# A change to a kernel

A Trainium2 kernel in raw Bass for eight cores. Each change is traced through the code before it is run; then its result is given, and at the end why.

## The inputs

From the reference program:

~~~python
D_MODEL = 1024
BATCH = 4
SEQ = 8192
DEPTH = 1
GRID_W = 64
CTX_LEN = 256
HEAD_DIM = 64
N_HEADS_DIFF = 8
N_HEADS_NA = 8
DIFF_QK_WIDTH = N_HEADS_DIFF * 2 * HEAD_DIM
DIFF_V_WIDTH = N_HEADS_DIFF * 2 * HEAD_DIM
NA_WIDTH = N_HEADS_NA * HEAD_DIM
IN_WIDTH = 2 * DIFF_QK_WIDTH + DIFF_V_WIDTH + 3 * NA_WIDTH + 2 * D_MODEL
NA_KH = 8
NA_KW = 16
Q_BLOCK = 128
ROPE_BASE = 10000.0
N_GROUPS = 4
EXPERTS_PER_GROUP = 8
N_EXPERTS = N_GROUPS * EXPERTS_PER_GROUP
TOP_K_IN_GROUP = 2
EXPERT_HIDDEN = 512
NORM_EPS = 1e-6
kernel_name = "hybrid_diffattn_natten_hmoe_block"
def setup_inputs(seed: int = 0) -> dict:
    key = jax.random.key(seed)
    ks = jax.random.split(key, 32)
    f32 = jnp.float32
    L, D = DEPTH, D_MODEL
    def nrm(k, shape, scale):
        return jax.random.normal(k, shape, f32) * scale
    def gain(k, shape):
        return 1.0 + 0.02 * jax.random.normal(k, shape, f32)
    return {
        "x": nrm(ks[0], (BATCH, SEQ, D), 1.0),
        "c": nrm(ks[1], (BATCH, D), 1.0),
        "ctx": nrm(ks[2], (BATCH, CTX_LEN, D), 1.0),
        "c_ctx": nrm(ks[3], (D,), 1.0),
        "w_ada": nrm(ks[4], (L, D, 6 * D), 0.5 * D ** -0.5),
        "b_ada": nrm(ks[5], (L, 6 * D), 0.02),
        "norm1_w": gain(ks[6], (L, D)),
        "norm2_w": gain(ks[7], (L, D)),
        "w_in": nrm(ks[8], (L, D, IN_WIDTH), D ** -0.5),
        "q_norm_a": gain(ks[9], (L, HEAD_DIM)),
        "k_norm_a": gain(ks[10], (L, HEAD_DIM)),
        "lambda_q1": nrm(ks[11], (L, HEAD_DIM), 0.1),
        "lambda_k1": nrm(ks[12], (L, HEAD_DIM), 0.1),
        "lambda_q2": nrm(ks[13], (L, HEAD_DIM), 0.1),
        "lambda_k2": nrm(ks[14], (L, HEAD_DIM), 0.1),
        "subln_a": gain(ks[15], (L, 2 * HEAD_DIM)),
        "q_norm_b": gain(ks[16], (L, HEAD_DIM)),
        "k_norm_b": gain(ks[17], (L, HEAD_DIM)),
        "na_rel_bias": nrm(ks[18], (L, N_HEADS_NA, 2 * NA_KH - 1, 2 * NA_KW - 1), 0.1),
        "w_branch_a": nrm(ks[19], (L, DIFF_V_WIDTH, D), DIFF_V_WIDTH ** -0.5),
        "w_branch_b": nrm(ks[20], (L, NA_WIDTH, D), NA_WIDTH ** -0.5),
        "w_out": nrm(ks[21], (L, D, D), D ** -0.5),
        "w_router_group": nrm(ks[22], (L, D, N_GROUPS), D ** -0.5),
        "b_router_group": nrm(ks[23], (L, N_GROUPS), 0.01),
        "w_router_expert": nrm(ks[24], (L, N_GROUPS, D, EXPERTS_PER_GROUP), D ** -0.5),
        "b_router_expert": nrm(ks[25], (L, N_GROUPS, EXPERTS_PER_GROUP), 0.01),
        "w_expert_gate": nrm(ks[26], (L, N_EXPERTS, D, EXPERT_HIDDEN), D ** -0.5),
        "w_expert_up": nrm(ks[27], (L, N_EXPERTS, D, EXPERT_HIDDEN), D ** -0.5),
        "w_expert_down": nrm(ks[28], (L, N_EXPERTS, EXPERT_HIDDEN, D), EXPERT_HIDDEN ** -0.5),
    }
~~~

## The kernel

This version passes the check below. Parts that the changes do not touch are left out, as marked.

~~~python
import contextlib
import numpy as np
import concourse.bass as bass
import concourse.mybir as mybir
from concourse.bass_utils import run_bass_kernel_spmd
F32 = mybir.dt.float32
BF16 = mybir.dt.bfloat16
I32 = mybir.dt.int32
AF = mybir.ActivationFunctionType
ALU = mybir.AluOpType
AX = mybir.AxisListType
D = 1024
NT = 8192
NOWN = 4096
NCTX = 256
NKA = NT + NCTX
NKB = 4608 + NCTX
# ... lines 18 to 22 left out
class Buf:
    __slots__ = ("name", "lw", "rd")
    def __init__(self, name=""):
        self.name = name
        self.lw = None
        self.rd = []
class Prog:
# ... lines 30 to 43 left out
    def _mksem(self, name):
        self.nsem += 1
        return self.stack.enter_context(self.nc.semaphore(f"{name}_{self.nsem}"))
# ... lines 47 to 49 left out
    def init_dma_pool(self, n, n_sw=8):
        for _ in range(n):
            self.dma_pool.append([self._mksem("dma"), 0])
        self.sw_pool = [[self._mksem("swdma"), 0] for _ in range(n_sw)]
        self.sw_i = 0
    def _dma_slot(self, eng):
        if eng == "pool":
            slot = self.sw_pool[self.sw_i % len(self.sw_pool)]
            self.sw_i += 1
        else:
            slot = self.dma_pool[self.dma_i % len(self.dma_pool)]
            self.dma_i += 1
        return slot
    def _wait(self, eng, h):
        if h is None:
            return
        sem, val, _ = h
# ... lines 67 to 71 left out
        self.q[eng].append(lambda e, sem=sem, val=val: e.wait_ge(sem, val))
# ... lines 73 to 92 left out
    def op(self, eng, fn, reads=(), writes=(), extra=(), inc=True):
        self._deps(eng, reads, writes, extra)
        self.ninstr += 1
        if not inc:
            self.q[eng].append(lambda e, fn=fn: fn(e))
            return None
        if self.cnt[eng] >= SEM_LIMIT:
            self._newsem(eng)
        self.cnt[eng] += 1
        sem = self.cur[eng]
        h = (sem, self.cnt[eng], eng)
        self.q[eng].append(lambda e, fn=fn, sem=sem: fn(e).then_inc(sem, 1))
        self._commit(h, reads, writes)
        return h
    def dma(self, eng, out, in_, reads=(), writes=(), extra=(), **kw):
        self._deps(eng, reads, writes, extra)
        slot = self._dma_slot(eng)
        if slot[1] > 0:
            self._wait(eng, (slot[0], slot[1], "dma"))
        if slot[1] >= SEM_LIMIT * 16:
            slot[0] = self._mksem("dma")
            slot[1] = 0
        sem = slot[0]
        slot[1] += 16
        h = (sem, slot[1], "dma")
        self.q[eng].append(lambda e, out=out, in_=in_, sem=sem, kw=kw:
                           e.dma_start(out=out, in_=in_, **kw).then_inc(sem, 16))
        self.ninstr += 1
        self._commit(h, reads, writes)
        return h
    def idma(self, fn, reads=(), writes=(), eng="pool"):
        self._deps(eng, reads, writes, ())
        slot = self._dma_slot(eng)
        if slot[1] > 0:
            self._wait(eng, (slot[0], slot[1], "dma"))
        if slot[1] >= SEM_LIMIT * 16:
            slot[0] = self._mksem("dma")
            slot[1] = 0
        sem = slot[0]
        slot[1] += 16
        h = (sem, slot[1], "dma")
        self.q[eng].append(lambda e, fn=fn, sem=sem: fn(e).then_inc(sem, 16))
# ... lines 135 to 137 left out
    def wait_all_dma(self, eng="sync"):
        for slot in self.dma_pool + self.sw_pool:
            if slot[1] > 0:
                self._wait(eng, (slot[0], slot[1], "dma"))
# ... lines 142 to 157 left out
def build(debug=(), upto=99, opts=None):
    opts = opts or {}
    nc = bass.Bass("TRN2", target_bir_lowering=False)
    K = Ctx()
    K.nc = nc
    def din(name, shape, dt=F32):
        return nc.dram_tensor(name, list(shape), dt, kind="ExternalInput").ap()
    def dscr(name, shape, dt):
        kind = "ExternalOutput" if name in debug else "Internal"
        return nc.dram_tensor(name, list(shape), dt, kind=kind).ap()
    I = {}
    I["xall"] = din("xall", [NKA, D])
    I["xT"] = din("xT", [33, 128, 2048])
    I["cc"] = din("cc", [2, D])
    I["ropec"] = din("ropec", [NKA, 64])
    I["ropes"] = din("ropes", [NKA, 64])
    I["w_ada"] = din("w_ada", [D, 6 * D])
    I["b_ada"] = din("b_ada", [1, 6 * D])
    I["norm1_w"] = din("norm1_w", [1, D])
    I["norm2_w"] = din("norm2_w", [1, D])
    I["w_in"] = din("w_in", [D, INW])
# ... lines 179 to 185 stand in the diff
    I["w_router"] = din("w_router", [D, 36])
    I["b_router"] = din("b_router", [1, 36])
    I["w_expert_gate"] = din("w_expert_gate", [32, D, 512])
    I["w_expert_up"] = din("w_expert_up", [32, D, 512])
    I["w_expert_down"] = din("w_expert_down", [32, 512, D])
    out = nc.dram_tensor("out", [NOWN, D], F32, kind="ExternalOutput").ap()
    S = {}
    S["M"] = dscr("M", [2, 6 * D], F32)
    S["QTA"] = dscr("QTA", [8, 128, NOWN], BF16)
    S["KTA"] = dscr("KTA", [8, 128, NKA], BF16)
# ... lines 196 to 202 stand in the diff
    S["XMID"] = dscr("XMID", [NOWN, D], F32)
    S["HX2"] = dscr("HX2", [NOWN, D], BF16)
    S["Y"] = dscr("Y", [NSLOT * 128, D], F32)
    S["WG16"] = dscr("WG16", [32 * 128, 8 * 512], BF16)
    S["WU16"] = dscr("WU16", [32 * 128, 8 * 512], BF16)
    S["WD16"] = dscr("WD16", [32 * 128, 4 * D], BF16)
    K.I, K.S, K.out = I, S, out
    with contextlib.ExitStack() as gst:
        P = Prog(nc, gst)
        P.init_dma_pool(12)
        K.P = P
        K.ident = gst.enter_context(nc.sbuf_tensor("ident", [128, 128], F32))
        K.identb = gst.enter_context(nc.sbuf_tensor("identb", [128, 128], BF16))
        K.b_ident = Buf("ident")
        K.b_identb = Buf("identb")
# ... lines 218 to 221 left out
        P.op("pool", lambda e: e.tensor_copy(K.identb[:], K.ident[:]), reads=[K.b_ident], writes=[K.b_identb])
        K.ccT = gst.enter_context(nc.sbuf_tensor("ccT", [128, 8, 2], F32))
        K.b_ccT = Buf("ccT")
# ... lines 225 to 228 left out
        phase3(K)
# ... lines 230 to 232 left out
        K.ninstr = P.ninstr
# ... lines 234 to 236 left out
def phase1(K):
    nc, P, I, S = K.nc, K.P, K.I, K.S
    with contextlib.ExitStack() as st:
        sb = lambda n, s, d: st.enter_context(nc.sbuf_tensor(n, s, d))
        ps = lambda n, s, d: st.enter_context(nc.psum_tensor(n, s, d))
# ... lines 242 to 250 left out
        b_xT = [Buf() for _ in range(NXT)]
# ... lines 252 to 254 left out
        b_xt = [Buf() for _ in range(3)]
# ... lines 256 to 259 left out
        b_rc, b_rs = [Buf() for _ in range(3)], [Buf() for _ in range(3)]
# ... lines 261 to 268 left out
        dg = [sb(f"p1_dg{i}", [128, 2, 128], F32) for i in range(2)]
        b_dg = [Buf(), Buf()]
        sq = [sb(f"p1_sq{i}", [128, 8, 64], F32) for i in range(3)]
        b_sq = [Buf() for _ in range(3)]
        NU = 2
        ra = [sb(f"p1_ra{i}", [128, 16, 64], F32) for i in range(NU)]
        rb = [sb(f"p1_rb{i}", [128, 16, 64], F32) for i in range(NU)]
        na = [sb(f"p1_na{i}", [128, 8, 64], F32) for i in range(NU)]
        tn = [sb(f"p1_tn{i}", [128, 24 * 64], BF16) for i in range(NU)]
        ss8 = [sb(f"p1_ss8{i}", [128, 24], F32) for i in range(NU)]
        r8 = [sb(f"p1_r8{i}", [128, 24], F32) for i in range(NU)]
# ... lines 280 to 285 stand in the diff
        b_stB = {u: [Buf(), Buf()] for u in "KQ"}
        ones = sb("p1_ones", [128, 128], F32)
        nhalf = sb("p1_nhalf", [128, 24], F32)
        b_c = Buf()
        NPC = 5
        pc = [ps(f"p1_pc{i}", [128, 512], F32) for i in range(NPC)]
        b_pc = [Buf() for _ in range(NPC)]
        pRB = ps("p1_pRB", [128, 512], F32)
        b_pRB = Buf()
        pTb = [ps(f"p1_pTb{i}", [128, 8, 128], BF16) for i in range(2)]
        b_pTb = [Buf(), Buf()]
        cnt = {"pc": 0, "pTb": 0, "sq": 0, "vg": 0, "u": 0}
        groups = [(18 + j, "B") for j in range(14)] + [(32, "C")] + [(16, "B1"), (17, "B1")] + [(j, "A") for j in range(16)]
        NG = len(groups)
        chunks_of = {"B": [2, 3, 4, 5], "B1": [2, 3, 7, 4, 5, 8], "C": [2, 3, 7, 4, 5, 8], "A": [2, 3, 7, 4, 5, 8, 0, 1, 6]}
        def issue_x(g):
            if g >= NG:
                return
            G = groups[g][0]
            jr = g % 3
            for t in range(2):
                u0 = G * 256 + t * 128
                j = (2 * g + t) % 3
                P.dma("sync", xt[j][:], I["xall"][u0:u0 + 128, :], writes=[b_xt[j]])
# ... lines 310 to 353 left out
        for kc in range(8):
# ... lines 355 to 357 left out
        for c in range(8):
            pi = c % NPC
# ... lines 360 to 390 left out
        def N1b(g):
# ... lines 392 to 394 left out
            kind = groups[g][1]
# ... lines 396 to 401 left out
            for u in ("KQ" if kind == "A" else "K"):
                gn = "k_norm_a" if u == "K" else "q_norm_a"
                P.op("dve", lambda e, u=u, gn=gn: e.tensor_tensor(out=cg[u][d][:], in0=rc[jr][:], in1=gains[gn][:].unsqueeze(1).to_broadcast([128, 2, 64]), op=ALU.mult),
                     reads=[b_rc[jr], b_gain[gn]], writes=[b_cg[u][d]])
                P.op("dve", lambda e, u=u, gn=gn: e.tensor_tensor(out=sg[u][d][:], in0=rs_[jr][:], in1=gsw[gn][:].unsqueeze(1).to_broadcast([128, 2, 64]), op=ALU.mult),
                     reads=[b_rs[jr], b_gsw[gn]], writes=[b_sg[u][d]])
        def N2(g):
# ... lines 409 to 411 left out
            G, kind = groups[g]
            m = 1 if kind == "C" else 0
            P.op("dve", lambda e: e.tensor_tensor(out=xT[j][:], in0=xT[j][:], in1=pRB[:, 0:256].unsqueeze(1).to_broadcast([128, 8, 256]), op=ALU.mult),
                 reads=[b_xT[j], b_pRB], writes=[b_xT[j]])
            for kc in range(8):
                P.op("act", lambda e, kc=kc: e.activation(out=hxT[d][:, kc, :], in_=xT[j][:, kc, :], func=AF.Identity,
                                                          scale=gm[:, m, kc:kc + 1], bias=shm[:, m, kc:kc + 1]),
                     reads=[b_xT[j], b_gm], writes=[b_hxT[d]])
            if kind == "A":
                P.dma("sync", S["HXT"][G], hxT[d][:].rearrange("p k t -> p (k t)"), reads=[b_hxT[d]])
        units = {}
        def chunk(i, c):
            g, t = i // 2, i % 2
            d = g % 2
            G, kind = groups[g]
            u0 = G * 256 + t * 128
            pi = cnt["pc"] % NPC
            cnt["pc"] += 1
            for kc in range(8):
# ... lines 431 to 445 stand in the diff
                units[(i, u)] = cnt["u"] % NU
                cnt["u"] += 1
            k = units[(i, u)]
            q = cnt["sq"] % 3
            cnt["sq"] += 1
            p3 = pc[pi][:].rearrange("p (h c) -> p h c", c=64)
            P.op("act", lambda e: e.activation(out=sq[q][:], in_=p3, func=AF.Square), reads=[b_pc[pi]], writes=[b_sq[q], b_pc[pi]])
            if c in (6, 7):
                gn = "k_norm_b" if u == "K" else "q_norm_b"
                P.op("dve", lambda e: e.tensor_tensor(out=na[k][:], in0=p3, in1=gains[gn][:].unsqueeze(1).to_broadcast([128, 8, 64]), op=ALU.mult),
                     reads=[b_pc[pi], b_gain[gn]], writes=[b_na[k]])
                s0 = 16
            else:
                s0 = 8 * (c % 2)
                P.op("dve", lambda e: e.tensor_tensor(out=ra[k][:, s0:s0 + 8, :], in0=p3, in1=cg[u][d][:, t:t + 1, :].to_broadcast([128, 8, 64]), op=ALU.mult),
                     reads=[b_pc[pi], b_cg[u][d]], writes=[b_ra[k]])
                p5 = pc[pi][:].rearrange("p (h x y f) -> p h x y f", x=2, y=2, f=16)
                r5 = rb[k][:, s0:s0 + 8, :].rearrange("p h (x y f) -> p h x y f", x=2, y=2)
                s5 = sg[u][d][:, t, :].rearrange("p (x y f) -> p x y f", x=2, y=2)
                for y in range(2):
                    P.op("dve", lambda e, y=y: e.tensor_tensor(out=r5[:, :, :, y, :], in0=p5[:, :, :, 1 - y, :],
                                                               in1=s5[:, :, y, :].unsqueeze(1).to_broadcast([128, 8, 2, 16]), op=ALU.mult),
                         reads=[b_pc[pi], b_sg[u][d]], writes=[b_rb[k]])
            P.op("dve", lambda e: e.tensor_reduce(out=ss8[k][:, s0:s0 + 8], in_=sq[q][:], axis=AX.X, op=ALU.add),
                 reads=[b_sq[q]], writes=[b_ss8[k]])
        def fin1(i, u):
            k = units[(i, u)]
            n = 16 if groups[i // 2][1] == "B" else 24
            P.op("dve", lambda e: e.tensor_scalar(out=ss8[k][:, 0:n], in0=ss8[k][:, 0:n], scalar1=1.0 / 64, scalar2=EPS,
                                                  op0=ALU.mult, op1=ALU.add), reads=[b_ss8[k]], writes=[b_ss8[k]])
            P.op("pool", lambda e: e.tensor_tensor(out=r8[k][:, 0:n], in0=ss8[k][:, 0:n], in1=nhalf[:, 0:n], op=ALU.pow),
                 reads=[b_ss8[k], b_c], writes=[b_r8[k]])
        def fin2(i, u):
            k = units[(i, u)]
            n = 16 if groups[i // 2][1] == "B" else 24
            t3 = tn[k][:].rearrange("p (a b) -> p a b", b=64)
            P.op("dve", lambda e: e.tensor_tensor(out=ra[k][:], in0=ra[k][:], in1=rb[k][:], op=ALU.add), reads=[b_ra[k], b_rb[k]], writes=[b_ra[k]])
            P.op("dve", lambda e: e.tensor_tensor(out=t3[:, 0:16, :], in0=ra[k][:], in1=r8[k][:, 0:16].unsqueeze(2).to_broadcast([128, 16, 64]), op=ALU.mult),
                 reads=[b_ra[k], b_r8[k]], writes=[b_tn[k]])
            if n == 24:
                P.op("dve", lambda e: e.tensor_tensor(out=t3[:, 16:24, :], in0=na[k][:], in1=r8[k][:, 16:24].unsqueeze(2).to_broadcast([128, 8, 64]), op=ALU.mult),
                     reads=[b_na[k], b_r8[k]], writes=[b_tn[k]])
        def fin3(i, u):
            k = units[(i, u)]
            g, t = i // 2, i % 2
            G, kind = groups[g]
            d = g % 2
            for (nt, off, stg, b_stg) in ([(8, 0, stA[u][d], b_stA[u][d])] + ([] if kind == "B" else [(4, 8, stB[u][d], b_stB[u][d])])):
                qi = cnt["pTb"] % 2
                cnt["pTb"] += 1
                for jj in range(nt):
                    P.op("pe", lambda e, jj=jj, off=off, qi=qi: e.transpose(pTb[qi][:, jj, :], tn[k][:, (off + jj) * 128:(off + jj + 1) * 128], K.identb[:]),
                         reads=[b_tn[k], K.b_identb], writes=[b_pTb[qi]], inc=(jj == nt - 1))
                P.op("act", lambda e, nt=nt, qi=qi, stg=stg: e.copy(out=stg[:, :, t * 128:(t + 1) * 128], in_=pTb[qi][:, 0:nt, :]),
                     reads=[b_pTb[qi]], writes=[b_stg])
            if t == 1:
                g0 = G * 256
                A_, B_ = ("KTA", "KTB") if u == "K" else ("QTA", "QTB")
                P.dma("sync", S[A_][:, :, g0:g0 + 256].rearrange("h p t -> p h t"), stA[u][d][:], reads=[b_stA[u][d]])
                if kind != "B":
                    gb0 = g0 if kind != "C" else 4608 + (g0 - NT)
                    P.dma("sync", S[B_][:, :, gb0:gb0 + 256].rearrange("h p t -> p h t"), stB[u][d][:], reads=[b_stB[u][d]])
# ... lines 508 to 521 left out
        for g in range(NG):
            kind = groups[g][1]
# ... lines 524 to 547 left out
def phase2(K, heads=range(8), qblocks=range(8), precast=True):
    nc, P, I, S = K.nc, K.P, K.I, K.S
    NKT = NKA // 128
    with contextlib.ExitStack() as st:
        sb = lambda n, s, d: st.enter_context(nc.sbuf_tensor(n, s, d))
        ps = lambda n, s, d: st.enter_context(nc.psum_tensor(n, s, d))
        KT = [sb(f"p2_KT{i}", [128, NKA], BF16) for i in range(2)]
        QT = [sb(f"p2_QT{i}", [128, NOWN], BF16) for i in range(2)]
        V = [sb(f"p2_V{i}", [128, NKT, 130], BF16) for i in range(2)]
        b_KT, b_QT, b_V = [Buf(), Buf()], [Buf(), Buf()], [Buf(), Buf()]
# ... lines 558 to 581 left out
        pS = [ps(f"p2_pS{i}", [128, 1024], F32) for i in range(2)]
        b_pS = [Buf(), Buf()]
        pO = [ps(f"p2_pO{i}", [128, 512], F32) for i in range(3)]
        b_pO = Buf()
        pTr = ps("p2_pTr", [128, 8, 128], BF16)
        b_pTr = Buf()
        NPT = 3
        pt = [sb(f"p2_pt{i}", [128, 1024], BF16) for i in range(NPT)]
        b_pt = [Buf() for _ in range(NPT)]
        def acc(j):
            return pO[j // 3][:, (j % 3) * 129:(j % 3) * 129 + 129]
        osb = [sb(f"p2_osb{i}", [128, 8, 129], F32) for i in range(2)]
        b_osb = [Buf(), Buf()]
        rz = sb("p2_rz", [128, 8], F32)
        b_rz = Buf()
# ... lines 597 to 605 left out
        onb = [sb(f"p2_on{i}", [128, 4, 128], BF16) for i in range(2)]
        b_on = [Buf(), Buf()]
        oT = [sb(f"p2_oT{i}", [128, 512], BF16) for i in range(2)]
        b_oT = [Buf(), Buf()]
        def load_head(h, par):
            P.dma("sync", KT[par][:], S["KTA"][h], writes=[b_KT[par]])
            P.dma("sync", QT[par][:], S["QTA"][h], writes=[b_QT[par]])
            vv = S["VA"][:, h * 128:(h + 1) * 128].rearrange("(kt p) d -> p kt d", p=128)
# ... lines 614 to 617 left out
        its = [(hi, h, qb, kt) for hi, h in enumerate(heads) for qb in qblocks for kt in range(NKT)]
        def emit_S(n):
            if n >= len(its):
                return
            hi, h, qb, kt = its[n]
            par = hi % 2
            sp = n % 2
            P.op("pe", lambda e: e.matmul(pS[sp][:, 0:512], lhsT=KT[par][0:64, kt * 128:(kt + 1) * 128],
                                          rhs=QT[par][0:64, qb * 512:(qb + 1) * 512], start=True, stop=True, tile_position=(0, 0)),
                 reads=[b_KT[par], b_QT[par]], writes=[b_pS[sp]], inc=False)
            P.op("pe", lambda e: e.matmul(pS[sp][:, 512:1024], lhsT=KT[par][64:128, kt * 128:(kt + 1) * 128],
                                          rhs=QT[par][64:128, qb * 512:(qb + 1) * 512], start=True, stop=True, tile_position=(64, 0)),
                 reads=[b_KT[par], b_QT[par]], writes=[b_pS[sp]])
        def fin_part1(oi):
            ob3 = osb[oi]
            P.op("dve", lambda e: e.tensor_copy(ob3[:, 0:3, :], pO[0][:, 0:387].rearrange("p (a b) -> p a b", b=129)), reads=[b_pO], writes=[b_osb[oi]])
            P.op("dve", lambda e: e.tensor_copy(ob3[:, 3:6, :], pO[1][:, 0:387].rearrange("p (a b) -> p a b", b=129)), reads=[b_pO], writes=[b_osb[oi]])
            P.op("dve", lambda e: e.tensor_copy(ob3[:, 6:8, :], pO[2][:, 0:258].rearrange("p (a b) -> p a b", b=129)), reads=[b_pO], writes=[b_osb[oi]])
            P.op("dve", lambda e: e.reciprocal(out=rz[:].unsqueeze(2), in_=ob3[:, :, 128:129]), reads=[b_osb[oi]], writes=[b_rz])
            P.op("dve", lambda e: e.tensor_scalar(out=rz[:, 4:8], in0=rz[:, 4:8], scalar1=lam[:, 0:1], scalar2=None, op0=ALU.mult),
                 reads=[b_rz, b_lam], writes=[b_rz])
            P.op("dve", lambda e: e.tensor_tensor(out=o2s[:], in0=ob3[:, 4:8, 0:128], in1=rz[:, 4:8].unsqueeze(2).to_broadcast([128, 4, 128]), op=ALU.mult),
                 reads=[b_osb[oi], b_rz], writes=[b_f])
            P.op("dve", lambda e: e.tensor_tensor(out=o1s[:], in0=ob3[:, 0:4, 0:128], in1=rz[:, 0:4].unsqueeze(2).to_broadcast([128, 4, 128]), op=ALU.mult),
                 reads=[b_osb[oi], b_rz], writes=[b_f])
            P.op("dve", lambda e: e.tensor_tensor(out=o1s[:], in0=o1s[:], in1=o2s[:], op=ALU.subtract), reads=[b_f], writes=[b_f])
            P.op("dve", lambda e: e.tensor_tensor(out=osq[:], in0=o1s[:], in1=o1s[:], op=ALU.mult), reads=[b_f], writes=[b_f])
            P.op("dve", lambda e: e.tensor_reduce(out=oss[:], in_=osq[:], axis=AX.X, op=ALU.add), reads=[b_f], writes=[b_oss])
            P.op("dve", lambda e: e.tensor_scalar(out=oss[:], in0=oss[:], scalar1=1.0 / 128, scalar2=EPS, op0=ALU.mult, op1=ALU.add),
                 reads=[b_oss], writes=[b_oss])
            P.op("pool", lambda e: e.tensor_tensor(out=ors[:], in0=oss[:], in1=nhalf4[:], op=ALU.pow), reads=[b_oss, b_nhalf], writes=[b_ors])
            P.op("dve", lambda e: e.tensor_tensor(out=o1s[:], in0=o1s[:], in1=ors[:].unsqueeze(2).to_broadcast([128, 4, 128]), op=ALU.mult),
                 reads=[b_f, b_ors], writes=[b_f])
            P.op("dve", lambda e: e.tensor_tensor(out=onb[oi][:], in0=o1s[:], in1=gsub[:].unsqueeze(1).to_broadcast([128, 4, 128]), op=ALU.mult),
                 reads=[b_f, b_gsub], writes=[b_on[oi]])
        def fin_part2(h, qb, oi):
            for qi in range(4):
                P.op("pe", lambda e, qi=qi: e.transpose(pTr[:, qi, :], onb[oi][:, qi, :], K.identb[:]),
                     reads=[b_on[oi], K.b_identb], writes=[b_pTr], inc=(qi == 3))
            P.op("dve", lambda e: e.tensor_copy(oT[oi][:].rearrange("p (a b) -> p a b", b=128), pTr[:, 0:4, :]),
                 reads=[b_pTr], writes=[b_oT[oi]])
            P.dma("sync", S["OAT"][h][:, qb * 512:(qb + 1) * 512], oT[oi][:], reads=[b_oT[oi]])
# ... lines 660 to 682 left out
        def ada_step(c, kt):
            d, c0 = c % 2, 2048 + c * 256
# ... lines 685 to 698 left out
        fin = 0
        pending = None
        ucast = 0
        for n, (hi, h, qb, kt) in enumerate(its):
            par = hi % 2
            if qb == qblocks[0] and kt == 0 and hi + 1 < len(heads):
                load_head(heads[hi + 1], (hi + 1) % 2)
            sp = n % 2
            pi = n % NPT
            P.op("act", lambda e, sp=sp, pi=pi: e.activation(out=pt[pi][:], in_=pS[sp][:], func=AF.Exp, scale=0.125),
                 reads=[b_pS[sp]], writes=[b_pt[pi]])
            emit_S(n + 2)
            for j in range(8):
                half, qi = j // 4, j % 4
                P.op("pe", lambda e, j=j, half=half, qi=qi, pi=pi, par=par, kt=kt: e.matmul(
                    acc(j), lhsT=pt[pi][:, half * 512 + qi * 128: half * 512 + (qi + 1) * 128], rhs=V[par][:, kt, 0:129],
                    start=(kt == 0 and j % 3 == 0), stop=(kt == NKT - 1), skip_group_check=True),
                     reads=[b_pt[pi], b_V[par]], writes=[b_pO], inc=(j == 7))
            if 1 <= hi * 8 + qb <= 16:
                ada_step(hi * 8 + qb - 1, kt)
            if kt == 20 and pending is not None:
                fin_part2(*pending)
                pending = None
            if n % 43 == 5 and ucast < len(units):
                emit_cast(ucast)
                ucast += 1
            if kt == NKT - 1:
                if pending is not None:
                    fin_part2(*pending)
                oi = fin % 2
                fin += 1
                fin_part1(oi)
                pending = (h, qb, oi)
        if pending is not None:
            fin_part2(*pending)
        while ucast < len(units):
# ... lines 735 to 901 stand in the diff
LANE = NSLOT // NLANE
def phase4(K):
    nc = K.nc
    with contextlib.ExitStack() as st:
        K.RT = st.enter_context(nc.sbuf_tensor("r_RT", [128, 32, 66], F32))
        K.b_RT = Buf("RT")
        phase4a(K)
        K.P.flush()
        phase4s(K)
def phase4a(K):
    nc, P, I, S = K.nc, K.P, K.I, K.S
    RT, b_RT = K.RT, K.b_RT
    with contextlib.ExitStack() as st:
        sb = lambda n, s, d: st.enter_context(nc.sbuf_tensor(n, s, d))
        ps = lambda n, s, d: st.enter_context(nc.psum_tensor(n, s, d))
# ... lines 917 to 922 left out
        b_Wga, b_Wgb, b_Wa, b_Wb, b_Wo = [[Buf() for _ in range(8)] for _ in range(5)]
# ... lines 924 to 988 left out
        hb = [sb(f"p4_hb{i}", [128, D], BF16) for i in range(2)]
# ... lines 990 to 1017 left out
        def part2(t):
            b, q, d = t // 4, t % 4, t % 2
            yd = b % 2
            u0 = t * 128
# ... lines 1022 to 1034 left out
        def part2b(t):
            d = t % 2
            u0 = t * 128
# ... lines 1038 to 1110 left out
        def V(fn, eng="dve"):
# ... lines 1112 to 1135 left out
def phase4s(K):
    nc, P, I, S = K.nc, K.P, K.I, K.S
    RT, b_RT = K.RT, K.b_RT
    IOA = bass.IndirectOffsetOnAxis
    with contextlib.ExitStack() as st:
        sb = lambda n, s, d: st.enter_context(nc.sbuf_tensor(n, s, d))
        ps = lambda n, s, d: st.enter_context(nc.psum_tensor(n, s, d))
# ... lines 1143 to 1202 left out
        R, b_R = cs[1 - a], b_cs[1 - a]
        G = sb("r_G", [128, 32, 32], F32)
# ... lines 1205 to 1207 left out
        pad = [sb(f"r_pad{i}", [128, 32], F32) for i in range(2)]
# ... lines 1209 to 1225 left out
        same = sb("r_same", [128, NSLOT], F32)
# ... lines 1227 to 1328 left out
        py = [ptflat, pwflat]
# ... lines 1330 to 1385 left out
        def issue_c(j):
# ... lines 1387 to 1389 left out
            P.idma(lambda e: e.indirect_dma_start(out=y1[d], out_offset=None, in_=S["Y"], in_offset=IOA(ap=posi[:, 32 + j:33 + j], axis=0),
# ... lines 1391 to 1406 left out
def _rope_tables(half):
    u = np.arange(NT)
    l = u // 64
    w = u % 64
    r = l if half == 0 else 127 - l
    pos = np.stack([r, w], axis=-1).astype(np.float32)
    inv_freq = (np.float32(10000.0) ** (-np.arange(16, dtype=np.float32) / np.float32(16))).astype(np.float32)
    ang = (pos[:, :, None] * inv_freq).astype(np.float32)
    cos = np.cos(ang).astype(np.float32)
    sin = np.sin(ang).astype(np.float32)
    C = np.ones((NKA, 2, 2, 16), np.float32)
    Sg = np.zeros((NKA, 2, 2, 16), np.float32)
    C[:NT, :, 0, :] = cos
    C[:NT, :, 1, :] = cos
    Sg[:NT, :, 0, :] = -sin
    Sg[:NT, :, 1, :] = sin
# ... lines 1423 to 1447 stand in the diff
    if half == 1:
        xb = xb.reshape(128, 64, D)[::-1].reshape(NT, D)
    xall = np.ascontiguousarray(np.concatenate([xb, np.asarray(inp["ctx"][b])], axis=0))
    C, Sg = _rope_tables(half)
    m = {
        "xall": xall,
        "xT": np.ascontiguousarray(xall.reshape(33, 256, 8, 128).transpose(0, 3, 2, 1)).reshape(33, 128, 2048),
        "cc": np.ascontiguousarray(np.stack([np.asarray(inp["c"][b]), np.asarray(inp["c_ctx"])], axis=0)),
        "ropec": C, "ropes": Sg,
        "w_ada": np.asarray(inp["w_ada"][0]), "b_ada": np.asarray(inp["b_ada"][0]).reshape(1, -1),
        "norm1_w": np.asarray(inp["norm1_w"][0]).reshape(1, -1), "norm2_w": np.asarray(inp["norm2_w"][0]).reshape(1, -1),
        "w_in": np.asarray(inp["w_in"][0]),
        "subln_a": np.asarray(inp["subln_a"][0]).reshape(1, -1),
        "nabias": _na_bias_tables(np.asarray(inp["na_rel_bias"][0]), half),
        "w_branch_a": np.asarray(inp["w_branch_a"][0]), "w_branch_b": np.asarray(inp["w_branch_b"][0]),
        "w_out": np.asarray(inp["w_out"][0]),
        "w_router": np.ascontiguousarray(np.concatenate(
            [np.asarray(inp["w_router_group"][0])] + [np.asarray(inp["w_router_expert"][0][g]) for g in range(4)], axis=1)),
        "b_router": np.concatenate([np.asarray(inp["b_router_group"][0]).reshape(-1),
                                    np.asarray(inp["b_router_expert"][0]).reshape(-1)]).reshape(1, 36),
        "w_expert_gate": np.asarray(inp["w_expert_gate"][0]), "w_expert_up": np.asarray(inp["w_expert_up"][0]),
        "w_expert_down": np.asarray(inp["w_expert_down"][0]),
    }
    for n in ("q_norm_a", "k_norm_a", "lambda_q1", "lambda_k1", "lambda_q2", "lambda_k2", "q_norm_b", "k_norm_b"):
        m[n] = np.asarray(inp[n][0]).reshape(1, -1)
    return {k: np.ascontiguousarray(v, dtype=np.float32) for k, v in m.items()}
def kernel(**inputs):
    nc, _ = build()
    in_maps = [prep_core_inputs(c, inputs) for c in range(8)]
    res = run_bass_kernel_spmd(nc, in_maps, core_ids=list(range(8)))
    outp = np.empty((4, NT, D), np.float32)
    for c in range(8):
        b, half = c // 2, c % 2
# ... lines 1481 to 1486 left out
~~~

## The check

Each version is built for the chip and then run in the instruction-level simulator with its race detector on. The run must end, and the outputs must be finite and agree with the reference within bounds. A version can fail by a data race, a semaphore race, a deadlock, NaN or inf, wrong values, a read of memory that it has not written, or a refusal by the build. The simulator fills memory that was never written with NaN and refuses most reads of bytes that still belong to an earlier tile.

## Change 1, to the kernel above

~~~diff
--- before.py
+++ after.py
@@ -179,7 +179,7 @@
     for n in ("q_norm_a", "k_norm_a", "lambda_q1", "lambda_k1", "lambda_q2", "lambda_k2", "q_norm_b", "k_norm_b"):
         I[n] = din(n, [1, 64])
     I["subln_a"] = din("subln_a", [1, 128])
-    I["nabias"] = din("nabias", [2, 8, 8, 128, 512])
+    I["nabias"] = din("nabias", [8, 128, 13 * 128])
     I["w_branch_a"] = din("w_branch_a", [D, D])
     I["w_branch_b"] = din("w_branch_b", [512, D])
     I["w_out"] = din("w_out", [D, D])
@@ -196,7 +196,7 @@
     S["VA"] = dscr("VA", [NKA, 1024], BF16)
     S["QTB"] = dscr("QTB", [4, 128, NOWN], BF16)
     S["KTB"] = dscr("KTB", [4, 128, NKB], BF16)
-    S["VB"] = dscr("VB", [NKB, 512], BF16)
+    S["VB"] = dscr("VB", [NKB, 528], BF16)
     S["HXT"] = dscr("HXT", [16, 128, 2048], BF16)
     S["OAT"] = dscr("OAT", [8, 128, NOWN], BF16)
     S["OBT"] = dscr("OBT", [4, 128, NOWN], BF16)
@@ -280,6 +280,10 @@
         b_ra, b_rb, b_na, b_tn, b_ss8, b_r8 = [[Buf() for _ in range(NU)] for _ in range(6)]
         vg = [sb(f"p1_vg{i}", [128, 512], BF16) for i in range(6)]
         b_vg = [Buf() for _ in range(6)]
+        vgb = [sb(f"p1_vgb{i}", [128, 8, 66], BF16) for i in range(2)]
+        b_vgb = [Buf(), Buf()]
+        for i in range(2):
+            P.op("pool", lambda e, i=i: e.memset(vgb[i][:, :, 64:66], 1.0), writes=[b_vgb[i]])
         stA = {u: [sb(f"p1_stA{u}{i}", [128, 8, 256], BF16) for i in range(2)] for u in "KQ"}
         stB = {u: [sb(f"p1_stB{u}{i}", [128, 4, 256], BF16) for i in range(2)] for u in "KQ"}
         b_stA = {u: [Buf(), Buf()] for u in "KQ"}
@@ -431,15 +435,17 @@
                 P.op("pe", lambda e, kc=kc: e.matmul(pc[pi][:], lhsT=hxT[d][:, kc, t * 128:(t + 1) * 128],
                                                      rhs=Wb[:, kc, c * 512:(c + 1) * 512], start=(kc == 0), stop=(kc == 7)),
                      reads=[b_hxT[d], b_W[c][kc]], writes=[b_pc[pi]], inc=(kc == 7))
-            if c in (4, 5, 8):
+            if c == 8:
+                w = i % 2
+                P.op("act", lambda e: e.copy(out=vgb[w][:, :, 0:64], in_=pc[pi][:].rearrange("p (h c) -> p h c", c=64)), reads=[b_pc[pi]], writes=[b_vgb[w]])
+                ub = u0 if kind != "C" else 4608 + (u0 - NT)
+                P.dma("sync", S["VB"][ub:ub + 128, :], vgb[w][:].rearrange("p h c -> p (h c)"), reads=[b_vgb[w]])
+                return
+            if c in (4, 5):
                 v = cnt["vg"] % 6
                 cnt["vg"] += 1
                 P.op("act", lambda e: e.copy(out=vg[v][:], in_=pc[pi][:]), reads=[b_pc[pi]], writes=[b_vg[v]])
-                if c == 8:
-                    ub = u0 if kind != "C" else 4608 + (u0 - NT)
-                    P.dma("sync", S["VB"][ub:ub + 128, :], vg[v][:], reads=[b_vg[v]])
-                else:
-                    P.dma("sync", S["VA"][u0:u0 + 128, (c - 4) * 512:(c - 3) * 512], vg[v][:], reads=[b_vg[v]])
+                P.dma("sync", S["VA"][u0:u0 + 128, (c - 4) * 512:(c - 3) * 512], vg[v][:], reads=[b_vg[v]])
                 return
             u = "K" if c in (2, 3, 7) else "Q"
             if c in (0, 2):
@@ -735,167 +741,151 @@
             emit_cast(ucast)
             ucast += 1
         P.wait_all_dma("sync")
-def phase3(K, pairs=range(4), slots=range(8)):
+def phase3(K):
     nc, P, I, S = K.nc, K.P, K.I, K.S
     NKT = NKB // 128
+    NB = 32
     with contextlib.ExitStack() as st:
         sb = lambda n, s, d: st.enter_context(nc.sbuf_tensor(n, s, d))
         ps = lambda n, s, d: st.enter_context(nc.psum_tensor(n, s, d))
-        KT2 = [sb(f"p3_KT{i}", [128, NKB], BF16) for i in range(2)]
-        QT2 = [sb(f"p3_QT{i}", [128, NOWN], BF16) for i in range(2)]
-        V2 = [sb(f"p3_V{i}", [128, NKT, 2, 66], BF16) for i in range(2)]
-        b_KT2, b_QT2 = [Buf(), Buf()], [Buf(), Buf()]
-        b_V2 = [[Buf(), Buf()] for _ in range(2)]
-        for i in range(2):
-            P.op("pool", lambda e, i=i: e.memset(V2[i][:, :, :, 64:66], 1.0), writes=b_V2[i])
-        EB2 = [sb(f"p3_EB{i}", [128, 2, 8, 2, 512], BF16) for i in range(2)]
-        b_EB2 = [Buf(), Buf()]
-        bstg = [sb(f"p3_bstg{i}", [128, 512], F32) for i in range(8)]
-        b_bstg = [Buf() for _ in range(8)]
-        pairs = list(pairs)
-        bunits = [(v, t, hh) for v in range(2) for t in range(8) for hh in range(2)]
-        def load_pair(pi_):
-            j, pp = pairs[pi_], pi_ % 2
-            P.dma("sync", KT2[pp][:], S["KTB"][j], writes=[b_KT2[pp]])
-            P.dma("sync", QT2[pp][:], S["QTB"][j], writes=[b_QT2[pp]])
-            vv = S["VB"][:, j * 128:(j + 1) * 128].rearrange("(kt p) (hh d) -> p kt hh d", p=128, hh=2)
-            for hh in range(2):
-                P.dma("sync", V2[pp][:, :, hh, 0:64], vv[:, :, hh, :], writes=[b_V2[pp][hh]])
-        def bias_dma(pi_, g):
-            j = pairs[pi_]
-            for q in range(4):
-                v, t, hh = bunits[g * 4 + q]
-                bi = (g % 2) * 4 + q
-                P.dma("sync", bstg[bi][:], I["nabias"][v, 2 * j + hh, t], writes=[b_bstg[bi]])
-        def bias_exp(pi_, g):
-            pp = pi_ % 2
-            for q in range(4):
-                v, t, hh = bunits[g * 4 + q]
-                bi = (g % 2) * 4 + q
-                P.op("act", lambda e, v=v, t=t, hh=hh, bi=bi: e.activation(out=EB2[pp][:, v, t, hh, :], in_=bstg[bi][:], func=AF.Exp),
-                     reads=[b_bstg[bi]], writes=[b_EB2[pp]])
-        pS = [ps(f"p3_pS{i}", [128, 1024], F32) for i in range(2)]
-        b_pS = [Buf(), Buf()]
-        pO = [ps(f"p3_pO{i}", [128, 512], F32) for i in range(2)]
+        KT = [sb(f"p3_KT{j}", [128, NKB], BF16) for j in range(4)]
+        QT = [sb(f"p3_QT{j}", [128, NOWN], BF16) for j in range(4)]
+        V = sb("p3_V", [128, NKT, 8, 66], BF16)
+        b_KT, b_QT = [[Buf() for _ in range(4)] for _ in range(2)]
+        vcuts = [(0, 6), (36, 38), (6, 14), (14, 25), (25, 36)]
+        b_V = [Buf() for _ in vcuts]
+        def bV(kti):
+            return [b_V[c] for c, (a, b) in enumerate(vcuts) if a <= kti < b]
+        EB = sb("p3_EB", [128, 8, 13, 128], BF16)
+        b_EB = [Buf() for _ in range(8)]
+        bstg = [sb(f"p3_bstg{i}", [128, 13 * 128], F32) for i in range(3)]
+        b_bstg = [Buf() for _ in range(3)]
+        def bias_dma(h):
+            P.dma("sync", bstg[h % 3][:], I["nabias"][h], writes=[b_bstg[h % 3]])
+        def bias_exp(h):
+            P.op("act", lambda e: e.activation(out=EB[:, h, :, :].rearrange("p a b -> p (a b)"), in_=bstg[h % 3][:], func=AF.Exp),
+                 reads=[b_bstg[h % 3]], writes=[b_EB[h]])
+        def load_pair(j):
+            P.dma("sync", KT[j][:], S["KTB"][j], writes=[b_KT[j]])
+            P.dma("sync", QT[j][:], S["QTB"][j], writes=[b_QT[j]])
+        vv = S["VB"].rearrange("(kt p) c -> p kt c", p=128)
+        def load_v(c):
+            a, b = vcuts[c]
+            P.dma("sync", V[:, a:b, :, :].rearrange("p k h c -> p k (h c)"), vv[:, a:b, :], writes=[b_V[c]])
+        load_pair(0)
+        bias_dma(0)
+        bias_dma(1)
+        load_v(0)
+        load_v(1)
+        bias_dma(2)
+        for c in (2, 3, 4):
+            load_v(c)
+        for j in range(1, 4):
+            load_pair(j)
+        bias_exp(0)
+        bias_exp(1)
+        pS = [ps(f"p3_pS{i}", [128, 1024], F32) for i in range(3)]
+        b_pS = [Buf() for _ in range(3)]
+        pO = ps("p3_pO", [128, 2, 65], F32)
         b_pO = Buf()
         pTr = ps("p3_pTr", [128, 8, 128], BF16)
         b_pTr = Buf()
-        NPT = 3
-        et = [sb(f"p3_et{i}", [128, 1024], BF16) for i in range(NPT)]
+        NPT = 6
+        et = [sb(f"p3_et{i}", [128, 896], BF16) for i in range(NPT)]
         b_et = [Buf() for _ in range(NPT)]
-        pm = [sb(f"p3_pm{i}", [128, 1024], BF16) for i in range(NPT)]
+        pm = [sb(f"p3_pm{i}", [128, 640], BF16) for i in range(NPT)]
         b_pm = [Buf() for _ in range(NPT)]
-        rz = sb("p3_rz", [128, 8], F32)
-        b_rz = Buf()
+        osb = [sb(f"p3_osb{i}", [128, 4, 130], F32) for i in range(2)]
+        b_osb = [Buf(), Buf()]
+        rz = [sb(f"p3_rz{i}", [128, 8], F32) for i in range(2)]
+        b_rz = [Buf(), Buf()]
         onb = [sb(f"p3_on{i}", [128, 4, 128], BF16) for i in range(2)]
         b_on = [Buf(), Buf()]
         oT = [sb(f"p3_oT{i}", [128, 512], BF16) for i in range(2)]
         b_oT = [Buf(), Buf()]
-        def acc(hh, qi):
-            return pO[hh][:, qi * 65:qi * 65 + 65]
-        fin = 0
-        n = 0
-        load_pair(0)
-        bias_dma(0, 0)
-        for g in range(8):
-            if g + 1 < 8:
-                bias_dma(0, g + 1)
-            bias_exp(0, g)
-        osb = [sb(f"p3_osb{i}", [128, 2, 260], F32) for i in range(2)]
-        b_osb = [Buf(), Buf()]
-        slots = list(slots)
-        its3 = [(pi_, si, idx) for pi_ in range(len(pairs)) for si in range(len(slots)) for idx in range(10)]
-        def ktis_of(s):
-            KR0 = min(max(8 * s - 4, 0), 112)
-            return [KR0 // 2 + t for t in range(8)] + [36, 37]
-        def emit_S(m):
-            if m >= len(its3):
+        its = [(j, i) for j in range(4) for i in range(NB)]
+        def tiles(i):
+            loc = [0, 1, 2, 3] if i < 2 else [i - 2 + t for t in range(5)]
+            return loc, loc + [36, 37]
+        def emit_S(n):
+            if n >= len(its):
                 return
-            pi_, si, idx = its3[m]
-            pp, s = pi_ % 2, slots[si]
-            kti = ktis_of(s)[idx]
-            sp = m % 2
-            KT, QT = KT2[pp], QT2[pp]
-            P.op("pe", lambda e: e.matmul(pS[sp][:, 0:512], lhsT=KT[0:64, kti * 128:(kti + 1) * 128],
-                                          rhs=QT[0:64, s * 512:(s + 1) * 512], start=True, stop=True, tile_position=(0, 0)),
-                 reads=[b_KT2[pp], b_QT2[pp]], writes=[b_pS[sp]], inc=False)
-            P.op("pe", lambda e: e.matmul(pS[sp][:, 512:1024], lhsT=KT[64:128, kti * 128:(kti + 1) * 128],
-                                          rhs=QT[64:128, s * 512:(s + 1) * 512], start=True, stop=True, tile_position=(64, 0)),
-                 reads=[b_KT2[pp], b_QT2[pp]], writes=[b_pS[sp]])
-        def fin_part1(oi):
+            j, i = its[n]
+            kts = tiles(i)[1]
+            sl = [(2 * n + hh) % 3 for hh in range(2)]
+            for t, kt in enumerate(kts):
+                for hh in range(2):
+                    r = slice(hh * 64, hh * 64 + 64)
+                    P.op("pe", lambda e, t=t, kt=kt, hh=hh, r=r: e.matmul(
+                        pS[sl[hh]][:, t * 128:(t + 1) * 128], lhsT=KT[j][r, kt * 128:(kt + 1) * 128], rhs=QT[j][r, i * 128:(i + 1) * 128],
+                        start=True, stop=True, tile_position=(hh * 64, 0)),
+                         reads=[b_KT[j], b_QT[j]], writes=[b_pS[sl[hh]]], inc=(t == len(kts) - 1))
+        def expm(n, hh):
+            j, i = its[n]
+            nl = len(tiles(i)[0])
+            w = (nl + 2) * 128
+            sl, b = (2 * n + hh) % 3, (2 * n + hh) % NPT
+            h = 2 * j + hh
+            v0 = 4 * i if i < 2 else 8
+            P.op("act", lambda e: e.activation(out=et[b][:, 0:w], in_=pS[sl][:, 0:w], func=AF.Exp, scale=0.125), reads=[b_pS[sl]], writes=[b_et[b]])
+            P.op("dve", lambda e: e.tensor_tensor(out=pm[b][:, 0:nl * 128], in0=et[b][:, 0:nl * 128],
+                                                  in1=EB[:, h, v0:v0 + nl, :].rearrange("p a b -> p (a b)"), op=ALU.mult),
+                 reads=[b_et[b], b_EB[h]], writes=[b_pm[b]])
+        def av(n):
+            j, i = its[n]
+            loc, kts = tiles(i)
             for hh in range(2):
-                P.op("dve", lambda e, hh=hh: e.tensor_copy(osb[oi][:, hh, :], pO[hh][:, 0:260]), reads=[b_pO], writes=[b_osb[oi]])
-            o4 = osb[oi][:].rearrange("p h (q c) -> p (h q) c", c=65)
-            P.op("dve", lambda e: e.reciprocal(out=rz[:].unsqueeze(2), in_=o4[:, :, 64:65]), reads=[b_osb[oi]], writes=[b_rz])
-            for hh in range(2):
-                P.op("dve", lambda e, hh=hh: e.tensor_tensor(out=onb[oi][:, :, hh * 64:(hh + 1) * 64], in0=o4[:, hh * 4:(hh + 1) * 4, 0:64],
-                                                             in1=rz[:, hh * 4:(hh + 1) * 4].unsqueeze(2).to_broadcast([128, 4, 64]), op=ALU.mult),
-                     reads=[b_osb[oi], b_rz], writes=[b_on[oi]])
-        def fin_part2(j, s, oi):
-            for qi in range(4):
-                P.op("pe", lambda e, qi=qi: e.transpose(pTr[:, qi, :], onb[oi][:, qi, :], K.identb[:]),
-                     reads=[b_on[oi], K.b_identb], writes=[b_pTr], inc=(qi == 3))
-            P.op("dve", lambda e: e.tensor_copy(oT[oi][:].rearrange("p (a b) -> p a b", b=128), pTr[:, 0:4, :]),
-                 reads=[b_pTr], writes=[b_oT[oi]])
-            P.dma("sync", S["OBT"][j][:, s * 512:(s + 1) * 512], oT[oi][:], reads=[b_oT[oi]])
+                b = (2 * n + hh) % NPT
+                for t, kt in enumerate(kts):
+                    src, b_src = (pm[b], b_pm[b]) if t < len(loc) else (et[b], b_et[b])
+                    P.op("pe", lambda e, t=t, kt=kt, hh=hh, src=src: e.matmul(
+                        pO[:, hh, :], lhsT=src[:, t * 128:(t + 1) * 128], rhs=V[:, kt, 2 * j + hh, 0:65],
+                        start=(t == 0), stop=(t == len(kts) - 1)),
+                         reads=[b_src] + bV(kt), writes=[b_pO], inc=(t == len(kts) - 1))
+            q, o = i % 4, (n // 4) % 2
+            P.op("dve", lambda e: e.tensor_copy(osb[o][:, q, :], pO[:].rearrange("p a b -> p (a b)")), reads=[b_pO], writes=[b_osb[o]])
+        def fin1(n):
+            o = (n // 4) % 2
+            o8 = osb[o][:].rearrange("p q (h c) -> p (q h) c", c=65)
+            P.op("dve", lambda e: e.reciprocal(out=rz[o][:].unsqueeze(2), in_=o8[:, :, 64:65]), reads=[b_osb[o]], writes=[b_rz[o]])
+            P.op("dve", lambda e: e.tensor_tensor(out=onb[o][:].rearrange("p q (h c) -> p (q h) c", c=64), in0=o8[:, :, 0:64],
+                                                  in1=rz[o][:].unsqueeze(2).to_broadcast([128, 8, 64]), op=ALU.mult),
+                 reads=[b_osb[o], b_rz[o]], writes=[b_on[o]])
+        def fin2(n):
+            o = (n // 4) % 2
+            for q in range(4):
+                P.op("pe", lambda e, q=q: e.transpose(pTr[:, q, :], onb[o][:, q, :], K.identb[:]),
+                     reads=[b_on[o], K.b_identb], writes=[b_pTr], inc=(q == 3))
+        def fin3(n):
+            j, i = its[n]
+            o, s = (n // 4) % 2, i // 4
+            P.op("dve", lambda e: e.tensor_copy(oT[o][:].rearrange("p (a b) -> p a b", b=128), pTr[:, 0:4, :]), reads=[b_pTr], writes=[b_oT[o]])
+            P.dma("sync", S["OBT"][j][:, s * 512:(s + 1) * 512], oT[o][:], reads=[b_oT[o]])
+        N = len(its)
         emit_S(0)
+        expm(0, 0)
         emit_S(1)
-        pending = None
-        gd = ge = 8
-        for m, (pi_, si, idx) in enumerate(its3):
-            j, pp, s = pairs[pi_], pi_ % 2, slots[si]
-            V, EB = V2[pp], EB2[pp]
-            nxt = pi_ + 1 if pi_ + 1 < len(pairs) else None
-            if idx == 0:
-                if si == 0:
-                    if pi_ > 0:
-                        while ge < 8:
-                            if gd < 8:
-                                bias_dma(pi_, gd)
-                                gd += 1
-                            bias_exp(pi_, ge)
-                            ge += 1
-                    gd = ge = 0 if nxt is not None else 8
-                    if nxt is not None:
-                        load_pair(nxt)
-                if nxt is not None:
-                    if gd < 8:
-                        bias_dma(nxt, gd)
-                        gd += 1
-                    if ge < gd - 1:
-                        bias_exp(nxt, ge)
-                        ge += 1
-            v = 0 if s == 0 else 1
-            kti = ktis_of(s)[idx]
-            sp, pi = m % 2, m % NPT
-            P.op("act", lambda e, sp=sp, pi=pi: e.activation(out=et[pi][:], in_=pS[sp][:], func=AF.Exp, scale=0.125),
-                 reads=[b_pS[sp]], writes=[b_et[pi]])
-            emit_S(m + 2)
-            if idx < 8:
-                P.op("dve", lambda e, pi=pi, v=v, idx=idx, EB=EB: e.tensor_tensor(out=pm[pi][:], in0=et[pi][:],
-                                                                                  in1=EB[:, v, idx, :, :].rearrange("p a b -> p (a b)"), op=ALU.mult),
-                     reads=[b_et[pi], b_EB2[pp]], writes=[b_pm[pi]])
-                src_t, b_src = pm[pi], b_pm[pi]
-            else:
-                src_t, b_src = et[pi], b_et[pi]
-            for hh in range(2):
-                for qi in range(4):
-                    P.op("pe", lambda e, hh=hh, qi=qi, src_t=src_t, kti=kti, idx=idx, V=V: e.matmul(
-                        acc(hh, qi), lhsT=src_t[:, hh * 512 + qi * 128: hh * 512 + (qi + 1) * 128], rhs=V[:, kti, hh, 0:65],
-                        start=(idx == 0 and qi == 0), stop=(idx == 9), skip_group_check=True),
-                         reads=[b_src] + b_V2[pp], writes=[b_pO], inc=(hh == 1 and qi == 3))
-            if idx == 4 and pending is not None:
-                fin_part2(*pending)
-                pending = None
-            if idx == 9:
-                if pending is not None:
-                    fin_part2(*pending)
-                oi = fin % 2
-                fin += 1
-                fin_part1(oi)
-                pending = (j, s, oi)
-        if pending is not None:
-            fin_part2(*pending)
+        hb = 2
+        for n in range(N + 4):
+            if n < N:
+                expm(n, 1)
+            if n + 1 < N:
+                expm(n + 1, 0)
+            if n % 12 == 2 and hb < 8:
+                bias_exp(hb)
+                hb += 1
+            elif n % 12 == 3 and hb < 8:
+                bias_dma(hb)
+            if n < N:
+                emit_S(n + 2)
+                av(n)
+            m = n - 1
+            if m >= 0 and m % 4 == 3 and m < N:
+                fin1(m)
+            m = n - 2
+            if m >= 0 and m % 4 == 3 and m < N:
+                fin2(m)
+                fin3(m)
         P.wait_all_dma("sync")
 BIG = 1.0e4
 NLANE = 4
@@ -1423,25 +1413,21 @@
     return C.reshape(NKA, 64), Sg.reshape(NKA, 64)
 def _na_bias_tables(rel_bias, half):
     pad = np.concatenate([rel_bias.reshape(8, -1), np.full((8, 1), NEG, np.float32)], axis=1)
-    out = np.empty((2, 8, 8, 128, 512), np.float32)
-    for v, slot in enumerate((0, 3)):
-        R = 8 * slot
-        KR0 = min(max(R - 4, 0), 112)
-        ql = R + np.arange(8)
-        kl = KR0 + np.arange(16)
-        g = (lambda a: a) if half == 0 else (lambda a: 127 - a)
-        qg = g(ql)[None, None, :, None]
-        kg = g(kl)[:, None, None, None]
-        kc = np.arange(64)[None, :, None, None]
-        qw = np.arange(64)[None, None, None, :]
-        r0 = np.clip(qg - 4, 0, 120)
-        c0 = np.clip(qw - 8, 0, 48)
-        valid = (kg >= r0) & (kg <= r0 + 7) & (kc >= c0) & (kc <= c0 + 15)
-        idx = (kg - qg + 7) * 31 + (kc - qw + 15)
-        idx = np.where(valid, idx, 465)
-        idx = np.broadcast_to(idx, (16, 64, 8, 64)).reshape(8, 128, 512)
-        out[v] = pad[:, idx]
-    return out
+    g = (lambda a: a) if half == 0 else (lambda a: 127 - a)
+    parts = []
+    for i, kts in ((0, range(0, 4)), (1, range(0, 4)), (8, range(6, 11))):
+        for kt in kts:
+            qg = g(2 * i + np.arange(2))[None, None, :, None]
+            kg = g(2 * kt + np.arange(2))[:, None, None, None]
+            kc = np.arange(64)[None, :, None, None]
+            qw = np.arange(64)[None, None, None, :]
+            r0 = np.clip(qg - 4, 0, 120)
+            c0 = np.clip(qw - 8, 0, 48)
+            valid = (kg >= r0) & (kg <= r0 + 7) & (kc >= c0) & (kc <= c0 + 15)
+            idx = (kg - qg + 7) * 31 + (kc - qw + 15)
+            idx = np.where(valid, idx, 465)
+            parts.append(np.broadcast_to(idx, (2, 64, 2, 64)).reshape(128, 128))
+    return pad[:, np.concatenate(parts, axis=1)]
 def prep_core_inputs(core, inp):
     b, half = core // 2, core % 2
     xb = np.asarray(inp["x"][b])
~~~

### Trace

1. The diff, in order.
 - `nabias` input becomes [8, 128, 1664].
 - `VB` scratch widens from 512 to 528 columns.
 - Phase 1 gains `vgb` (2 × [128, 8, 66] bf16) with a Pool memset of columns 64:66. Chunk 8 goes through `vgb` to `VB`; chunks 4 and 5 keep `vg`.
 - `phase3` is rewritten. All four pairs stay resident in `KT`, `QT`, `V`, `EB`; work goes in 128-query blocks. Three `pS` of two banks, one `pO` [128, 2, 65], one `pTr`, six `et`/`pm`, two `osb`.
 - `_na_bias_tables` builds 13 tiles of 128×128 per head.

2. `VB` producers. Chunk 8 runs for kinds A (rows 0..4095), B1 (groups 16 and 17, rows 4096..4607) and C (4608..4863), which is all 4864 rows. Each row is 8 × 66 = 528 elements. The ACT copy fills 0:64 of each head, and the memset filled 64:66 earlier. The copy lists `b_vgb[w]` as a write, so it depends on the memset and on the DMA that read the buffer at i−2. Phase 3's V load therefore finds real data and the ones column. Growth in phase 1 is 2112 bytes; the total cannot be formed there.

3. V load. `vcuts` covers 0–6, 36–38, 6–14, 14–25 and 25–36, the whole 38 tiles. Source `vv[:, a:b, :]` is [128, n, 528]; destination is [128, n, (8·66)]. `bV(kt)` returns exactly one buffer for every kt. Head 2j+hh matches the old column j·128 + hh·64.

4. Bias geometry. Half 0, block i has query rows 2i and 2i+1 and key rows 2i−4 to 2i+4, so tiles i−2..i+2. Half 1 flips to local rows q−3..q+4, up to 2i+5, still tile i+2. Blocks 0 and 1 clip to rows 0..7, tiles 0..3. Block 2 (rows 4, 5) starts at rows 0 and 1 in half 0, unclipped. In half 1, qg = 123 gives r0 = 119, also unclipped. Table offsets are 0, 4, 8 and `v0` gives 0, 4, 8. The index depends on kg−qg only, so block 8 represents all the rest. Block 31 reaches tile 33, inside 36. The array is [8, 128, 13·128], matching the input.

5. SBUF bytes per partition: KT 38912, QT 32768, V 40128, EB 26624, bstg 19968, et 10752, pm 7680, osb 4160, rz 64, onb 2048, oT 2048: 185152, plus under 1 KiB for the identities and `ccT`. The Trainium skill's SBUF page gives about 208 KiB usable on trn2, so there is room.

6. `pS` rotation. `emit_S(0)` fills slots 0, 1. `expm(0,0)` reads slot 0, then `emit_S(1)` writes 2, 0. At n=0 `expm(0,1)` reads slot 1, `expm(1,0)` reads 2, and `emit_S(2)` writes 1, 2. At n=1 `expm(1,1)` reads 0, `expm(2,0)` reads 1, and `emit_S(3)` writes 0, 1. Every reader is queued before the next writer, and `b_pS` orders them. The two row tiles write different tensors of two whole banks each, so concurrent row tiles do not meet in a bank. Seven tiles use columns 0..895, and no 128-column output crosses a bank.

7. Does `pm` lose its WAR wait? `op` with `inc=False` returns before `_commit`. In `av` only the last matmul increments, and that one reads `et` (a context tile), so PE's reads of `pm[b]` are never recorded. The next DVE write of `pm[b]`, three iterations on, gets no direct PE wait. However, that DVE op also reads `et[b]`, so it waits for the ACT exp that wrote it. That exp has `b_et[b]` as a write and must wait for PE's last matmul of `av(n)` for the same hh, whose read is committed. Matmuls complete in program order, as the Trainium skill's TensorE page states, so the `pm` reads are finished. The chain PE → ACT → DVE closes it.

8. Uninitialised columns. For i<2, w = 768: context tiles t = 4, 5 read `et` 512..767, and `pm` 0..511 is written. For i≥2, w = 896 and `pm` uses 640. Nothing is read beyond what was written.

9. Accumulation in `pO`. The hh=0 group runs start to stop before hh=1 starts in the same bank. The second start clears bits, not data (the Trainium skill's PSUM page), and the first group needs no more additions. The next `av` waits for the DVE copy through `b_pO`.

10. Bias pacing. Exps for heads 0, 1 precede the loop; heads 2..7 come at n = 2, 14, 26, 38, 50, 62. First uses are n = 31 (heads 2, 3), 63 (4, 5), 95 (6, 7). Loads of 3..7 come at n = 3, 15, 27, 39, 51. All precede, and `bstg[h % 3]` reuse waits for an exp already queued.

11. Deadlock. PE's `emit_S(n+2)` waits for exps queued before it; `av(n)` waits for DVE products queued earlier; ACT's `et` reuse waits for `av(n−2)` or older; `fin2` waits for `fin1`, one iteration earlier. The loop runs to N+3 = 131; block 127 gets `fin1` at n=128 and `fin2`/`fin3` at n=129. No cycle.

12. `pO` is 520 bytes, the first PSUM tensor here smaller than a bank. Would `pTr` then start in the same bank? If allocation packed bytes, `fin2`'s transposes, queued straight after `av(n)`, could write that bank while DVE copies `pO`: a collision. If every tensor starts on a bank, the count is 6 + 1 + 1 = 8 and all is disjoint. The printed lines do not show the raw allocator's rounding; the bump allocator is described as giving disjoint bank ranges to tensors alive together, and the design totals exactly eight banks. That leaves a residual risk, not a demonstrated fault.

13. Finish views. `osb` q stride 130 and h stride 65 merge into eight rows of 65; `rz` is [128, 8]; `onb` splits 128 as 2 × 64. `fin1` runs after q = 3, so all four q are written. The operands are legal for DVE, and Pool touches no PSUM.

14. Forecast: the riskiest new access is the unrecorded `pm` read, closed by the `et` chain in step 7; sharing of `pO`'s bank remains a smaller doubt. The version should pass.

Verdict before the run: it passes the check (chance of passing: 83 in 100).

### Result

The version passed the check. It also gave the right result on a Trainium2 chip.

## Why change 1 passed

A near version failed with a data race:

~~~text
PsumBankConflict: PSUM bank conflict (core 0): PE WRITE(p3_pS0) and the earlier PE WRITE(p3_pS0) both use PSUM bank 0, partitions 0-31, and nothing orders them: the earlier instruction is PE instruction #47304 and engine PE is only synchronized with PE instructions through #47297. PSUM collision: two Tensor Engine matmuls from different row tiles (stationary operands at SBUF partitions 0 and 64, tiling mode 64x128) write the same PSUM bank quadrant (partitions 0-127 and 0-127) without ordering. The PE array runs different row tiles of one tiling mode concurrently; on trn2 this is NRT error 1004 (PSUM_COLLISION) at 4 or more fp32 columns per matmul and silently wrong sums at 1-2 columns.
[cut]
~~~

From that version to this one:

~~~diff
--- before.py
+++ after.py
@@ -864,10 +864,12 @@
         N = len(its)
         emit_S(0)
+        expm(0, 0)
         emit_S(1)
         hb = 2
         for n in range(N + 4):
             if n < N:
-                expm(n, 0)
                 expm(n, 1)
+            if n + 1 < N:
+                expm(n + 1, 0)
             if n % 12 == 2 and hb < 8:
                 bias_exp(hb)
~~~

The risk lies in three `pS` tensors serving two blocks of two heads. `sl = [(2 * n + hh) % 3 for hh in range(2)]` puts block 0 in slots 0 and 1, and block 1 in 2 and 0. So `emit_S(1)` head 1 (SBUF partitions 64–127) rewrites the slot that head 0 (partitions 0–63) filled. The line `expm(0, 0)` before `emit_S(1)` makes that write wait, through `b_pS`, for the exp, which itself waited for the earlier matmuls. In the loop, `expm(n + 1, 0)` before `emit_S(n + 2)` does the same for slot (2n+2) % 3.

The near version lacked the first line and called `expm(n, 0)` in the loop, so no reader stood between the two writers. Its message names two PE writes to `p3_pS0` from row tiles 0 and 64. The pair is likely `emit_S(0)` head 0 and `emit_S(1)` head 1; the message does not say which calls. In that order the code would also have the first exp read block 1's scores (not run further).

The rule, in the message and on the Trainium skill's PSUM page, is that different row tiles of one tiling mode must not write one bank quadrant unordered; PE's program order is not enough. Within one `emit_S`, the two heads use different tensors.

The trace in hindsight. The forecast was right. Step 6 decided it: its slots 0, 1, then 2, 0, then 1, 2, then 0, 1 recount correctly, with each reader queued before the next writer. Its sentence "The two row tiles write different tensors of two whole banks each" holds only within one `emit_S`: from block to block the row tiles swap tensors, and the exps queued between the writes keep them apart. Step 4's "The index depends on kg−qg only" is false: `idx` also uses `kc - qw`, the same in every block. Step 10's "n = 31 (heads 2, 3), 63 (4, 5), 95 (6, 7)" is false for the odd heads: heads 3, 5 and 7 are first used at n = 32, 64 and 96. Step 12 leaned on a guess about allocator rounding; the simulator reported no `pO`/`pTr` bank conflict, and the chip result was right.

To carry over. When row-tiled matmuls rotate over a number of PSUM buffers that makes the two row tiles swap buffers, check that a reader of each buffer is queued before the next tile's write, in the prologue as well as in the loop.
